# Ordering of the first two weight units' hi/lo split between VectorE and GpSimd

A Trainium2 kernel in raw Bass, reviewed for correctness before it was run.

## The reference

~~~python
import jax, jax.numpy as jnp
from jax import lax
import numpy as np
D_MODEL = 1024
BATCH = 1
SEQ = 512
DEPTH = 1
CHUNK = 128
RET_HEADS = 4
RET_DK = 128
RET_DV = 256
RET_QK_W = RET_HEADS * RET_DK
RET_V_W = RET_HEADS * RET_DV
SGU_GROUPS = 4
SGU_W = 1024
SGU_GW = SGU_W // SGU_GROUPS
D_FF = 2816
CONV_W = 3
ROPE_BASE = 10000.0
EPS = 1e-6
IN_SPLITS = (RET_QK_W, RET_QK_W, RET_V_W, RET_V_W, SGU_W, SGU_W, D_MODEL, D_MODEL)
IN_W = sum(IN_SPLITS)
def _rmsnorm(x, g):
    xf = x.astype(jnp.float32)
    y = xf * lax.rsqrt(jnp.mean(xf * xf, axis=-1, keepdims=True) + EPS)
    return (y * g.astype(jnp.float32)).astype(x.dtype)
def _layernorm(x, g=None, b=None):
    xf = x.astype(jnp.float32)
    mu = jnp.mean(xf, axis=-1, keepdims=True)
    var = jnp.mean(jnp.square(xf - mu), axis=-1, keepdims=True)
    y = (xf - mu) * lax.rsqrt(var + EPS)
    if g is not None:
        y = y * g.astype(jnp.float32) + b.astype(jnp.float32)
    return y.astype(x.dtype)
def _rotary(t):
    S, d = t.shape[1], t.shape[-1]
    half = d // 2
    inv_freq = 1.0 / (ROPE_BASE ** (jnp.arange(half, dtype=jnp.float32) / half))
    ang = jnp.arange(S, dtype=jnp.float32)[:, None] * inv_freq[None, :]
    cos = jnp.cos(ang)[None, :, None, :].astype(t.dtype)
    sin = jnp.sin(ang)[None, :, None, :].astype(t.dtype)
    t1, t2 = t[..., :half], t[..., half:]
    return jnp.concatenate([t1 * cos - t2 * sin, t1 * sin + t2 * cos], axis=-1)
def _to_chunks(t):
    B, S, H, d = t.shape
    return t.reshape(B, S // CHUNK, CHUNK, H, d).transpose(0, 3, 1, 2, 4)
def _from_chunks(t):
    B, H, N, C, d = t.shape
    return t.transpose(0, 2, 3, 1, 4).reshape(B, N * C, H, d)
def _retention_one_direction(q, k, v, log_gamma, strict):
    dt = q.dtype
    idx = jnp.arange(CHUNK, dtype=jnp.float32)
    diff = idx[:, None] - idx[None, :]
    mask = (diff > 0) if strict else (diff >= 0)
    lg = log_gamma[:, None, None]
    dmat = jnp.where(mask[None], jnp.exp(jnp.where(mask, diff, 0.0)[None] * lg), 0.0)
    s = jnp.einsum('bhncd,bhnmd->bhncm', q, k) * dmat[None, :, None].astype(dt)
    intra = jnp.einsum('bhncm,bhnme->bhnce', s, v)
    zeta = jnp.exp((CHUNK - 1.0 - idx)[None, :] * log_gamma[:, None]).astype(dt)
    xi = jnp.exp((idx + 1.0)[None, :] * log_gamma[:, None]).astype(dt)
    decay_c = jnp.exp(CHUNK * log_gamma).astype(dt)[None, :, None, None]
    kv = jnp.einsum('bhnmd,bhnme->nbhde', k, v * zeta[None, :, None, :, None])
    def step(state, kv_n):
        return decay_c * state + kv_n, state
    _, r_prev = lax.scan(step, jnp.zeros_like(kv[0]), kv)
    cross = jnp.einsum('bhncd,nbhde->bhnce', q * xi[None, :, None, :, None], r_prev)
    return intra + cross
def _retention_branch(q, k, v, g, ret_decay_logit, w_ret_o):
    B, S, _ = q.shape
    q = _rotary(q.reshape(B, S, RET_HEADS, RET_DK))
    k = _rotary(k.reshape(B, S, RET_HEADS, RET_DK)) * (RET_DK ** -0.5)
    v = v.reshape(B, S, RET_HEADS, RET_DV)
    log_gamma = jax.nn.log_sigmoid(ret_decay_logit.astype(jnp.float32))
    fwd = _retention_one_direction(_to_chunks(q), _to_chunks(k), _to_chunks(v), log_gamma[0], False)
    qb, kb, vb = (jnp.flip(t, axis=1) for t in (q, k, v))
    bwd = _retention_one_direction(_to_chunks(qb), _to_chunks(kb), _to_chunks(vb), log_gamma[1], True)
    o = _from_chunks(fwd) + jnp.flip(_from_chunks(bwd), axis=1)
    o = _layernorm(o).reshape(B, S, RET_V_W)
    return (o * jax.nn.silu(g)) @ w_ret_o
def _sgu_branch(u, sv, sgu_ln_g, sgu_ln_b, w_spatial, b_spatial, w_sgu_o):
    B, S, _ = u.shape
    u = jax.nn.gelu(u)
    sv = _layernorm(jax.nn.gelu(sv), sgu_ln_g, sgu_ln_b)
    svc = sv.reshape(B, S // CHUNK, CHUNK, SGU_GROUPS, SGU_GW)
    mixed = jnp.einsum('gpq,bnqgc->bnpgc', w_spatial, svc) + b_spatial.T[None, None, :, :, None]
    y = u * mixed.reshape(B, S, SGU_W)
    return y @ w_sgu_o
def _conv_gated_mlp(h, w_up, conv_w, conv_b, w_down):
    hid = h @ w_up
    c = hid.shape[-1]
    hid = lax.conv_general_dilated(
        hid, conv_w.reshape(CONV_W, 1, c), window_strides=(1,),
        padding=((CONV_W // 2, CONV_W // 2),),
        dimension_numbers=('NWC', 'WIO', 'NWC'), feature_group_count=c) + conv_b
    a, b = jnp.split(hid, 2, axis=-1)
    return (jax.nn.gelu(a) * b) @ w_down
def first_inputs(seed: int = 0) -> dict:
    key = jax.random.key(seed)
    ks = jax.random.split(key, 20)
    f32 = jnp.float32
    nrm = lambda k, shape, s: jax.random.normal(k, shape, f32) * s
    gamma0 = 1.0 - 2.0 ** (-5.0 - np.arange(RET_HEADS, dtype=np.float32))
    logit0 = jnp.asarray(np.log(gamma0) - np.log1p(-gamma0), f32)
    return {
        "x": nrm(ks[0], (BATCH, SEQ, D_MODEL), 1.0),
        "g_pre_mix": 1.0 + nrm(ks[1], (D_MODEL,), 0.05),
        "w_in": nrm(ks[2], (D_MODEL, IN_W), D_MODEL ** -0.5),
        "ret_decay_logit": logit0[None, :] + nrm(ks[3], (2, RET_HEADS), 0.1),
        "sgu_ln_g": 1.0 + nrm(ks[4], (SGU_W,), 0.05),
        "sgu_ln_b": nrm(ks[5], (SGU_W,), 0.02),
        "w_spatial": nrm(ks[6], (SGU_GROUPS, CHUNK, CHUNK), CHUNK ** -0.5),
        "b_spatial": nrm(ks[7], (SGU_GROUPS, CHUNK), 0.02),
        "w_ret_o": nrm(ks[8], (RET_V_W, D_MODEL), RET_V_W ** -0.5),
        "w_sgu_o": nrm(ks[9], (SGU_W, D_MODEL), SGU_W ** -0.5),
        "w_out": nrm(ks[10], (D_MODEL, D_MODEL), D_MODEL ** -0.5),
        "g_post_mix": 1.0 + nrm(ks[11], (D_MODEL,), 0.05),
        "g_pre_ffn": 1.0 + nrm(ks[12], (D_MODEL,), 0.05),
        "w_up": nrm(ks[13], (D_MODEL, 2 * D_FF), D_MODEL ** -0.5),
        "conv_w": nrm(ks[14], (CONV_W, 2 * D_FF), CONV_W ** -0.5),
        "conv_b": nrm(ks[15], (2 * D_FF,), 0.02),
        "w_down": nrm(ks[16], (D_FF, D_MODEL), D_FF ** -0.5),
        "g_post_ffn": 1.0 + nrm(ks[17], (D_MODEL,), 0.05),
    }
def first_block(x, g_pre_mix, w_in, ret_decay_logit, sgu_ln_g, sgu_ln_b, w_spatial, b_spatial,
              w_ret_o, w_sgu_o, w_out, g_post_mix, g_pre_ffn, w_up, conv_w, conv_b, w_down,
              g_post_ffn):
    for _ in range(DEPTH):
        h = _rmsnorm(x, g_pre_mix)
        proj = h @ w_in
        q, k, v, g, u, sv, a_ret, a_sgu = jnp.split(proj, list(np.cumsum(IN_SPLITS)[:-1]), axis=-1)
        y_ret = _retention_branch(q, k, v, g, ret_decay_logit, w_ret_o)
        y_sgu = _sgu_branch(u, sv, sgu_ln_g, sgu_ln_b, w_spatial, b_spatial, w_sgu_o)
        merged = jax.nn.sigmoid(a_ret) * y_ret + jax.nn.sigmoid(a_sgu) * y_sgu
        x = x + _rmsnorm(merged @ w_out, g_post_mix)
        h2 = _rmsnorm(x, g_pre_ffn)
        x = x + _rmsnorm(_conv_gated_mlp(h2, w_up, conv_w, conv_b, w_down), g_post_ffn)
    return x
HEAD_DIM = 64
A_HEADS = 8
A_KV_HEADS = 2
IDX_HEADS = 8
IDX_DIM = 64
TOPK_MAX = 256
B_HEADS = 8
B_KV_HEADS = 2
WINDOW = 128
Q_BLOCK = 128
D_FF_2 = 4 * D_MODEL
ROPE_THETA = 10000.0
RMS_EPS = 1e-6
LN_EPS = 1e-6
A_Q = A_HEADS * HEAD_DIM
A_KV = A_KV_HEADS * HEAD_DIM
IDX_Q = IDX_HEADS * IDX_DIM
B_Q = B_HEADS * HEAD_DIM
B_KV = B_KV_HEADS * HEAD_DIM
SPLIT_SIZES = (A_Q, A_KV, A_KV, IDX_Q, IDX_DIM, IDX_HEADS, B_Q, B_KV, B_KV, D_MODEL, D_MODEL)
D_IN = sum(SPLIT_SIZES)
def rmsnorm(x, g):
    xf = x.astype(jnp.float32)
    y = xf * lax.rsqrt(jnp.mean(xf * xf, axis=-1, keepdims=True) + RMS_EPS)
    return (y * g.astype(jnp.float32)).astype(x.dtype)
def layernorm(x, w, b):
    xf = x.astype(jnp.float32)
    mu = jnp.mean(xf, axis=-1, keepdims=True)
    var = jnp.mean(jnp.square(xf - mu), axis=-1, keepdims=True)
    y = (xf - mu) * lax.rsqrt(var + LN_EPS)
    return (y * w.astype(jnp.float32) + b.astype(jnp.float32)).astype(x.dtype)
def rope_tables(L, dim):
    inv = 1.0 / (ROPE_THETA ** (jnp.arange(0, dim, 2, dtype=jnp.float32) / dim))
    ang = jnp.arange(L, dtype=jnp.float32)[:, None] * inv[None, :]
    return jnp.cos(ang), jnp.sin(ang)
def apply_rope(x, cos, sin):
    xf = x.astype(jnp.float32)
    x1, x2 = jnp.split(xf, 2, axis=-1)
    c = cos[None, :, None, :]
    s = sin[None, :, None, :]
    return jnp.concatenate([x1 * c - x2 * s, x2 * c + x1 * s], axis=-1).astype(x.dtype)
def dsa_branch(q, k, v, q_idx, k_idx, w_idx, topk):
    Bn, L, H, dh = q.shape
    G = k.shape[2]
    R = H // G
    nb = L // Q_BLOCK
    kpos = jnp.arange(L)
    k_idx32 = k_idx.astype(jnp.float32)
    scale = HEAD_DIM ** -0.5
    def one_block(i):
        start = i * Q_BLOCK
        qb = lax.dynamic_slice_in_dim(q, start, Q_BLOCK, axis=1)
        qib = lax.dynamic_slice_in_dim(q_idx, start, Q_BLOCK, axis=1)
        wb = lax.dynamic_slice_in_dim(w_idx, start, Q_BLOCK, axis=1)
        qpos = start + jnp.arange(Q_BLOCK)
        s = jnp.einsum('bqhd,bkd->bqhk', qib.astype(jnp.float32), k_idx32)
        score = jnp.einsum('bqhk,bqh->bqk', jax.nn.relu(s), wb.astype(jnp.float32))
        causal = kpos[None, :] <= qpos[:, None]
        score = jnp.where(causal[None], score, -jnp.inf)
        _, sel = lax.top_k(score, topk)
        ks = jax.vmap(lambda kk, ii: kk[ii])(k, sel)
        vs = jax.vmap(lambda vv, ii: vv[ii])(v, sel)
        valid = sel <= qpos[None, :, None]
        qg = qb.reshape(Bn, Q_BLOCK, G, R, dh).astype(jnp.float32)
        logits = jnp.einsum('bqgrd,bqkgd->bqgrk', qg, ks.astype(jnp.float32)) * scale
        logits = jnp.where(valid[:, :, None, None, :], logits, -jnp.inf)
        p = jax.nn.softmax(logits, axis=-1)
        o = jnp.einsum('bqgrk,bqkgd->bqgrd', p, vs.astype(jnp.float32))
        return o.reshape(Bn, Q_BLOCK, H * dh).astype(q.dtype)
    out = lax.map(one_block, jnp.arange(nb))
    return jnp.transpose(out, (1, 0, 2, 3)).reshape(Bn, L, H * dh)
def swa_branch(q, k, v, sinks):
    Bn, L, H, dh = q.shape
    G = k.shape[2]
    R = H // G
    W = WINDOW
    nb = L // W
    qb = q.reshape(Bn, nb, W, G, R, dh).astype(jnp.float32)
    pad = ((0, 0), (W, 0), (0, 0), (0, 0))
    kp = jnp.pad(k, pad).reshape(Bn, nb + 1, W, G, dh)
    vp = jnp.pad(v, pad).reshape(Bn, nb + 1, W, G, dh)
    kb = jnp.concatenate([kp[:, :-1], kp[:, 1:]], axis=2).astype(jnp.float32)
    vb = jnp.concatenate([vp[:, :-1], vp[:, 1:]], axis=2).astype(jnp.float32)
    logits = jnp.einsum('bnqgrd,bnkgd->bngrqk', qb, kb) * (HEAD_DIM ** -0.5)
    rel = jnp.arange(W)[:, None] + W - jnp.arange(2 * W)[None, :]
    kabs = jnp.arange(nb)[:, None] * W - W + jnp.arange(2 * W)[None, :]
    mask = ((rel >= 0) & (rel < W))[None, :, :] & (kabs >= 0)[:, None, :]
    logits = jnp.where(mask[None, :, None, None, :, :], logits, -jnp.inf)
    sink = jnp.broadcast_to(sinks.astype(jnp.float32).reshape(1, 1, G, R, 1, 1), logits.shape[:-1] + (1,))
    p = jax.nn.softmax(jnp.concatenate([logits, sink], axis=-1), axis=-1)[..., :-1]
    o = jnp.einsum('bngrqk,bnkgd->bnqgrd', p, vb)
    return o.reshape(Bn, L, H * dh).astype(q.dtype)
def second_inputs(seed: int = 0) -> dict:
    key = jax.random.key(seed)
    ks = jax.random.split(key, 14)
    f32 = jnp.float32
    nrm = lambda k, shape: jax.random.normal(k, shape, dtype=f32)
    return {
        "x": nrm(ks[0], (BATCH, SEQ, D_MODEL)),
        "attn_norm_w": 1.0 + 0.02 * nrm(ks[1], (DEPTH, D_MODEL)),
        "w_in": nrm(ks[2], (DEPTH, D_MODEL, D_IN)) * D_MODEL ** -0.5,
        "idx_k_norm_w": 1.0 + 0.02 * nrm(ks[3], (DEPTH, IDX_DIM)),
        "idx_k_norm_b": 0.02 * nrm(ks[4], (DEPTH, IDX_DIM)),
        "sinks": 0.5 * nrm(ks[5], (DEPTH, B_HEADS)),
        "w_branch_a": nrm(ks[6], (DEPTH, A_Q, D_MODEL)) * A_Q ** -0.5,
        "w_branch_b": nrm(ks[7], (DEPTH, B_Q, D_MODEL)) * B_Q ** -0.5,
        "w_out": nrm(ks[8], (DEPTH, D_MODEL, D_MODEL)) * D_MODEL ** -0.5,
        "mlp_norm_w": 1.0 + 0.02 * nrm(ks[9], (DEPTH, D_MODEL)),
        "w_up": nrm(ks[10], (DEPTH, D_MODEL, D_FF_2)) * D_MODEL ** -0.5,
        "w_down": nrm(ks[11], (DEPTH, D_FF_2, D_MODEL)) * D_FF_2 ** -0.5,
        "final_norm_w": 1.0 + 0.02 * nrm(ks[12], (D_MODEL,)),
    }
def second_block(x, attn_norm_w, w_in, idx_k_norm_w, idx_k_norm_b, sinks, w_branch_a, w_branch_b,
              w_out, mlp_norm_w, w_up, w_down, final_norm_w):
    Bn, L, _ = x.shape
    topk = min(TOPK_MAX, L // 4)
    cos, sin = rope_tables(L, HEAD_DIM)
    cos_i, sin_i = rope_tables(L, IDX_DIM)
    offsets = [sum(SPLIT_SIZES[:i + 1]) for i in range(len(SPLIT_SIZES) - 1)]
    w_scale = (IDX_HEADS ** -0.5) * (IDX_DIM ** -0.5)
    for l in range(DEPTH):
        h = rmsnorm(x, attn_norm_w[l])
        proj = jnp.einsum('bld,de->ble', h, w_in[l])
        a_q, a_k, a_v, i_q, i_k, i_w, b_q, b_k, b_v, g_a, g_b = jnp.split(proj, offsets, axis=-1)
        a_q = apply_rope(a_q.reshape(Bn, L, A_HEADS, HEAD_DIM), cos, sin)
        a_k = apply_rope(a_k.reshape(Bn, L, A_KV_HEADS, HEAD_DIM), cos, sin)
        a_v = a_v.reshape(Bn, L, A_KV_HEADS, HEAD_DIM)
        i_q = apply_rope(i_q.reshape(Bn, L, IDX_HEADS, IDX_DIM), cos_i, sin_i)
        i_k = layernorm(i_k, idx_k_norm_w[l], idx_k_norm_b[l])
        i_k = apply_rope(i_k[:, :, None, :], cos_i, sin_i)[:, :, 0, :]
        i_w = i_w * w_scale
        o_a = dsa_branch(a_q, a_k, a_v, i_q, i_k, i_w, topk)
        b_q = apply_rope(b_q.reshape(Bn, L, B_HEADS, HEAD_DIM), cos, sin)
        b_k = apply_rope(b_k.reshape(Bn, L, B_KV_HEADS, HEAD_DIM), cos, sin)
        b_v = b_v.reshape(Bn, L, B_KV_HEADS, HEAD_DIM)
        o_b = swa_branch(b_q, b_k, b_v, sinks[l])
        y_a = jnp.einsum('ble,ed->bld', o_a, w_branch_a[l])
        y_b = jnp.einsum('ble,ed->bld', o_b, w_branch_b[l])
        mix = jax.nn.sigmoid(g_a) * y_a + jax.nn.sigmoid(g_b) * y_b
        x = x + jnp.einsum('bld,de->ble', mix, w_out[l])
        h2 = rmsnorm(x, mlp_norm_w[l])
        u = jax.nn.relu(jnp.einsum('bld,df->blf', h2, w_up[l]))
        x = x + jnp.einsum('blf,fd->bld', u * u, w_down[l])
    return rmsnorm(x, final_norm_w)
def setup_inputs(seed=0):
    out = dict(first_inputs(seed))
    for name, value in second_inputs(seed + 1).items():
        if name != "x":
            out[name + "_2"] = value
    return out
def reference(
    x, g_pre_mix, w_in, ret_decay_logit, sgu_ln_g, sgu_ln_b, w_spatial, b_spatial, w_ret_o,
    w_sgu_o, w_out, g_post_mix, g_pre_ffn, w_up, conv_w, conv_b, w_down, g_post_ffn,
    attn_norm_w_2, w_in_2, idx_k_norm_w_2, idx_k_norm_b_2, sinks_2, w_branch_a_2, w_branch_b_2,
    w_out_2, mlp_norm_w_2, w_up_2, w_down_2, final_norm_w_2,
):
    x = first_block(
        x, g_pre_mix, w_in, ret_decay_logit, sgu_ln_g, sgu_ln_b, w_spatial, b_spatial, w_ret_o,
        w_sgu_o, w_out, g_post_mix, g_pre_ffn, w_up, conv_w, conv_b, w_down, g_post_ffn,
    )
    return second_block(
        x, attn_norm_w_2, w_in_2, idx_k_norm_w_2, idx_k_norm_b_2, sinks_2, w_branch_a_2,
        w_branch_b_2, w_out_2, mlp_norm_w_2, w_up_2, w_down_2, final_norm_w_2,
    )
_drawn_inputs = setup_inputs
def setup_inputs(seed=0):
    import zlib
    import numpy as np
    out = dict(_drawn_inputs(seed))
    spreads = {}
    factors = {'sgu_ln_b': 3.733,
     'b_spatial': 4.121,
     'conv_b': 3.042,
     'attn_norm_w_2': 8.0,
     'idx_k_norm_w_2': 8.0,
     'idx_k_norm_b_2': 8.0,
     'sinks_2': 41.012,
     'mlp_norm_w_2': 4.093,
     'final_norm_w_2': 8.05}
    for name, (base, spread) in spreads.items():
        noise = np.random.default_rng([zlib.crc32(name.encode()), seed]).standard_normal(out[name].shape)
        drawn = base * np.exp(spread * noise) if base else spread * noise
        out[name] = __import__('jax').numpy.asarray(drawn.astype(out[name].dtype))
    for name, factor in factors.items():
        out[name] = (out[name] * factor).astype(out[name].dtype)
    return out
~~~

## The kernel before

This version failed with a semaphore race:

~~~text
SemaphoreRace: Pool (I-684) increments semaphore 110:unit_split from 2 to 3 and is not ordered after SP (I-168)'s wait for it >= 2, which can be met by DVE (I-10009) (incremented it to 1), DVE (I-10015) (incremented it to 2) and also by DVE (I-10009) (incremented it to 1) and this update: on hardware the wait may pass after either.
~~~

Parts that the change does not touch are left out, as marked.

~~~python
import concourse.bass as bass
from concourse import mybir
from contextlib import ExitStack
P = 128
D = 1024
S = 512
NT = S // P
KT = D // P
RET_H, RET_DK, RET_DV = 4, 128, 256
SGU_G = 4
FF = 2816
FB = FF // P
FF2 = 4096
HD = 64
HEADS, KV_HEADS = 8, 2
TOPK = min(256, S // 4)
EPS = 1e-6
NEG = -1.0e30
LOWEST = -3.0e38
STRIP = (2 * NT - 1) * P
IN1_G = 2 * RET_H * RET_DK + RET_H * RET_DV
IN1_U = IN1_G + RET_H * RET_DV
# ... lines 23 to 31 left out
IB_W = IN2_BQ - IN2_IQ2
PAIRS = 2 * NT * HEADS
TILE = [0, 1, 2, 3, 3, 2, 1, 0]
GA_IN = 6
GA_PARTS = 4 * (KT - GA_IN)
PARTS = [2 + 4 * n for n in range(GA_PARTS)] + [46 + 3 * n // 2 for n in range(16)]
A_T_AT = [4, 5, 6, 7, 8]
# ... lines 39 to 65 left out
EVENTS = attention_events()
TICKETED = [e for e in EVENTS if has_ticket(*e)]
RETENTION = [("scores", 0), ("scores", 1), ("values", 0), ("scores", 2), ("values", 1),
             ("scores", 3), ("values", 2), ("values", 3)]
TICKETS = [("h1", 8), ("conv_cols", 1), ("spatial_T", 1), ("qkvg", 20), ("qk_T", 8), ("g_end", 4), ("ret", 24), ("sv", 8),
# ... lines 71 to 77 left out
UNITS = [("qkvg", 12), ("sv", 4), ("u", 4), ("a_ret", 4), ("y_ret", 4), ("a_sgu", 4), ("y_sgu", 4),
# ... lines 79 to 88 left out
ROTATING, COLUMN_BANK, VALUES_BANK = 5, 5, 6
# ... lines 90 to 101 left out
BANK = banks()
TURN = [BANK[:t].count(BANK[t]) for t in range(N_TICKETS)]
U0, N_UNITS = starts(UNITS)
UNIT = 2048
GIVEN = [0, *range(U0["out1"], N_UNITS)]
JOINT = {phase: U0[phase] + n - 2 for phase, n in (("out1", 4), ("down1", FB // 2), ("out2", 4), ("down2_1", 8))}
NEXT = {"out1": "up1", "down1": "kv_iq", "out2": "up2_0"}
# ... lines 109 to 117 left out
SLOT, FREE = slot_tables()
# ... lines 119 to 126 left out
B_KV = [T0["b_kv_0"], T0["b_kv_0"] + 1, T0["b_kv_1"], T0["b_kv_1"] + 1]
G_B = [T0["g_b_0"], T0["g_b_1"], T0["g_b_2"]] + [T0["g_b_3"] + n for n in range(5)]
G_A = [T0["g_a"] + c for c in range(GA_IN)] + [column_ticket(0, c) for c in range(GA_IN, KT)]
Y_B = [column_ticket(1, c) for c in range(KT)]
OTB_AT = 40
HI_AT = {1: U0["y_b"], GA_PARTS + 1: U0["y_b"] + 1, GA_PARTS + 9: U0["y_a"]}
# ... lines 133 to 142 left out
ORDER = completion_order()
# ... lines 144 to 155 left out
def two_blocks(nc: bass.Bass, a, out: bass.AP):
    f32 = mybir.dt.float32
    f32r = mybir.dt.float32r
    ALU = mybir.AluOpType
    ACT = mybir.ActivationFunctionType
    ctx = ExitStack()
    with ctx:
        BASE = (nc.sbuf_base + 31) // 32 * 32
        KB = 1024
# ... lines 165 to 182 left out
        A = small0 + 3776 + 832
# ... lines 184 to 259 left out
        m2_hi = at("m2_hi", [P, KT, S], A, f32r)
        oTb_hi = at("oTb_hi", [P, NT, S], 16 * KB, f32r)
        oTb_lo = at("oTb_lo", [P, NT, S], 24 * KB, f32r)
        oTa_hi = at("oTa_hi", [P, NT, S], 32 * KB, f32r)
        oTa_lo = at("oTa_lo", [P, NT, S], 40 * KB, f32r)
        f2_hi = at("f2_hi", [P, 16, S], A, f32r)
        f2_lo = at("f2_lo", [P, 16, S], A + 32 * KB, f32r)
        f2_t = at("f2_t", [P, 4, S], A + 64 * KB)
        out_rows = at("out_rows", [P, NT, D], A + 72 * KB)
        spare_at = {"out1": ((80, 88), (64, 72)), "down1": ((0, 8), (16, 24)), "out2": ((16, 24), (48, 56)),
                    "down2_1": ((0, 8),)}
        spare = {(phase, n): [at(f"{part}_{phase}_{n}", [P, UNIT], A + k * KB, f32r)
                              for part, k in zip(("spare_hi", "spare_lo"), pair)]
                 for phase, pairs in spare_at.items() for n, pair in enumerate(pairs)}
        def slot_of(u):
            s = SLOT[u]
            return (w_hi[:, s, :], w_lo[:, s, :]) if s in (0, 1) else [tile[:, :] for tile in spare[s]]
        ps = ctx.enter_context(nc.psum_tensor("ps", [P, 8, S], f32))
        def sem(name):
            return ctx.enter_context(nc.semaphore(name))
        x_loaded = [sem(f"x_loaded{t}") for t in range(NT)]
        tables_loaded = sem("tables_loaded")
        gains_loaded = sem("gains_loaded")
        raw_loaded = [sem(f"raw_loaded{s}") for s in range(2)]
        unit_hi = sem("unit_hi")
        hi_given = sem("hi_given")
        unit_split = sem("unit_split")
        first_loaded = [sem(f"first_loaded{h}") for h in range(2)]
        first_hi = sem("first_hi")
        idle_set = sem("idle_set")
        ones_set = sem("ones_set")
        gain_made = sem("gain_made")
        tail_squares = sem("tail_squares")
        tail_bias = sem("tail_bias")
        unit_started = sem("unit_started")
        psum_ready = sem("psum_ready")
        evacuated = [sem(f"evacuated{b}") for b in range(8)]
        dve_step = sem("dve_step")
        act_step = sem("act_step")
        eps_set = sem("eps_set")
        zero_set = sem("zero_set")
        rms_made = sem("rms_made")
        x_added = sem("x_added")
        h_made = sem("h_made")
        hi_made = sem("hi_made")
        spatial_b_loaded = sem("spatial_b_loaded")
        ik_gain_loaded = sem("ik_gain_loaded")
        ident_loaded = sem("ident_loaded")
        hot = sem("hot")
        lo_made = sem("lo_made")
        gamma_arg = sem("gamma_arg")
        gamma_exp = sem("gamma_exp")
        decay_arg = sem("decay_arg")
        decay_made = sem("decay_made")
        qk_rotated = sem("qk_rotated")
        o_stats = sem("o_stats")
        o_rms = sem("o_rms")
        o_gated = sem("o_gated")
        sv_stats = sem("sv_stats")
        sv_rms = sem("sv_rms")
        sv_normed = sem("sv_normed")
        centre = sem("centre")
        left = sem("left")
        gelu_made = sem("gelu_made")
        gated = sem("gated")
        f_hi_made = sem("f_hi_made")
        f_made = sem("f_made")
        ik_stats = sem("ik_stats")
        ik_rms = sem("ik_rms")
        i_rotated = sem("i_rotated")
        b_rotated = sem("b_rotated")
        a_rotated = sem("a_rotated")
        probs_made = sem("probs_made")
        sigmoids_made = sem("sigmoids_made")
        sinks_arg = sem("sinks_arg")
        sinks_exp = sem("sinks_exp")
        o2_made = sem("o2_made")
        values_made = sem("values_made")
        pads_zeroed = sem("pads_zeroed")
        squared = sem("squared")
        f2_hi_made = sem("f2_hi_made")
        f2_made = sem("f2_made")
        out_made = sem("out_made")
        stored = sem("stored")
        def bank(t):
            return ps[:, BANK[t], :]
        def await_psum(engine, t, i=0):
            engine.wait_ge(psum_ready, i * 8 + (ORDER[t] + 1))
        def await_evacuated(engine, t, i=0):
            engine.wait_ge(evacuated[BANK[t]], i + (TURN[t] + 1))
        block = ctx.enter_context(nc.Block())
        @block.sync
        def _(sp):
            def load(u, src, k, i=0, per=0):
                if u >= 2 or per:
                    sp.wait_ge(unit_split, i * (2 * per) + 2 * (u - 1))
                if len(src.shape) == 4:
                    dst = raw[:, u % 2, :].rearrange("p (k h n) -> p k h n", k=k, h=2)
                    parts = [(dst[:, :, h, :], src[:, :, h, :]) for h in range(2)]
                else:
                    dst = raw[:, u % 2, 0:k * src.shape[2]].rearrange("p (k n) -> p k n", k=k)
                    parts = [(dst[:, h:h + k // 2, :], src[:, h:h + k // 2, :]) for h in (0, k // 2)]
                for h, (part, of) in enumerate(parts):
                    sp.dma_start(part, of).then_inc(raw_loaded[u % 2] if u else first_loaded[h], 16)
            def load_x(t):
                sp.dma_start(x[:, t, :], a["x"][0, t * P:(t + 1) * P, :]).then_inc(x_loaded[t], 16)
            load_x(0)
            load_x(1)
            def rows(name):
                return a[name].rearrange("(k p) n -> p k n", p=P)
            def wide(name, c, n=512):
                w = rows(name)
                return [w[:, h * 4:h * 4 + 4, c:c + n] for h in range(2)]
            w1 = rows("w_in")
            u = U0["qkvg"]
            first, second = wide("w_in", 0)
            load(u, first, 4)
            load_x(2)
            load_x(3)
            load(u + 1, second, 4)
            for src, dst in ((a["rope1"], rope1), (a["distance"], distance), (a["rope2"], rope2), (a["band"], band)):
                sp.dma_start(dst[:], src).then_inc(tables_loaded, 16)
            sp.dma_start(lg, a["ret_decay_logit"].rearrange("a h -> (a h)").partition_broadcast(P)).then_inc(
                tables_loaded, 16)
            sp.dma_start(sink, a["sinks"][0, :].partition_broadcast(P)).then_inc(tables_loaded, 16)
            sp.dma_start(spatial[:, :, :], a["w_spatial"].rearrange("g p q -> p g q")).then_inc(tables_loaded, 16)
            sp.dma_start(conv_rows[:, 0:3, :], a["conv_w"].rearrange("t (j c) -> j t c", c=P)).then_inc(
                tables_loaded, 16)
            sp.dma_start(conv_rows[:, 3, :], a["conv_b"].rearrange("(j c) -> j c", c=P)).then_inc(tables_loaded, 16)
            for h, src in enumerate(wide("w_in", 512)):
                load(u + 2 + h, src, 4)
            with sp.Fori(1, 3) as i:
                for b in range(2):
                    for h in range(2):
                        load(u + 2 * b + h, w1[:, h * 4:h * 4 + 4, bass.ds(i * 1024 + b * 512, 512)], 4, i, 4)
            for b in range(2):
                for h, src in enumerate(wide("w_in", IN1_SV + b * 512)):
                    load(U0["sv"] + 2 * b + h, src, 4)
            def narrow(phase, name, c, n=4):
                for j in range(n):
                    load(U0[phase] + j, rows(name)[:, :, c + j * 256:c + j * 256 + 256], KT)
            narrow("u", "w_in", IN1_U)
            narrow("a_ret", "w_in", IN1_AR)
            narrow("y_ret", "w_ret_o", 0)
            narrow("a_sgu", "w_in", IN1_AS)
            narrow("y_sgu", "w_sgu_o", 0)
            def long(phase, name, n, row0=0):
                w = rows(name)
                with sp.Fori(0, n // 2) as i:
                    for j in range(2):
                        load(U0[phase] + j, w[:, bass.ds(i * 4 + (row0 + 2 * j), 2), :], 2, i, 2)
                if n % 2:
                    load(U0[phase] + n - 1, w[:, row0 + 2 * n - 2:row0 + 2 * n, :], 2)
            long("out1", "w_out", 4)
            up = a["w_up"].rearrange("(k p) (h j n) -> p k h j n", p=P, h=2, n=P)
            with sp.Fori(0, FB // 2) as i:
                for j in range(2):
                    blocks = up[:, :, :, bass.ds(i * 2 + j, 1), :].rearrange("p k h a n -> p k h (a n)")
                    load(U0["up1"] + j, blocks, KT, i, 2)
            long("down1", "w_down", FB // 2)
            def load_wide2(phase, c, n=512):
                for h, src in enumerate(wide("w_in2", c, n)):
                    load(U0[phase] + h, src, 4)
            load_wide2("kv_iq", IN2_AK)
            load_wide2("iq_ik", IN2_IQ2, IB_W)
            load_wide2("b_q", IN2_BQ)
            load(U0["b_kv"], rows("w_in2")[:, :, IN2_BK:IN2_GA], KT)
            narrow("g_b", "w_in2", IN2_GB)
            load_wide2("a_q", 0)
            narrow("g_a", "w_in2", IN2_GA)
            for phase, name in (("y_b", "w_branch_b"), ("y_a", "w_branch_a")):
                for j in range(2):
                    load(U0[phase] + j, rows(name)[:, :, j * 512:j * 512 + 512], 4)
            long("out2", "w_out2", 4)
            w_up2 = rows("w_up2")
            for half in range(2):
                with sp.Fori(0, 4) as i:
                    for j in range(2):
                        load(U0[f"up2_{half}"] + j,
                             w_up2[:, :, bass.ds(i * 512 + (half * 2048 + j * 256), 256)], KT, i, 2)
                long(f"down2_{half}", "w_down2", 8, 16 * half)
            for t in range(NT - 1):
                sp.wait_ge(out_made, t + 1)
                sp.dma_start(out[0, t * P:(t + 1) * P, :], out_rows[:, t, :]).then_inc(stored, 16)
            sp.wait_ge(out_made, NT)
            sp.dma_start(out[0, S - P:S, 0:D // 2], out_rows[:, NT - 1, 0:D // 2]).then_inc(stored, 16)
            sp.wait_ge(stored, 16 * (NT + 1))
        @block.gpsimd
        def _(pool):
            def split(u, i=0, n=UNIT):
                s = u % 2
                hi, lo = slot_of(u)
                given = u in GIVEN
                if not given:
                    pool.wait_ge(raw_loaded[s], i * 32 + raw_count(u))
                    if u >= 2:
                        pool.wait_ge(unit_started, i * 2 + FREE[u])
                    nc.gpsimd.tensor_tensor(hi[:, 0:n], raw[:, s, 0:n], zero.broadcast_to([P, n]),
                                            ALU.add).then_inc(unit_hi, 1)
                pool.wait_ge(hi_given if given else unit_hi, i * 2 + hi_count(u))
                for half in range(2):
                    c = slice(half * n // 2, (half + 1) * n // 2)
                    nc.gpsimd.tensor_tensor(lo[:, c], raw[:, s, c], hi[:, c].bitcast(f32),
                                            ALU.subtract).then_inc(unit_split, 1)
            def split_all(u, end):
                if u % 2:
                    split(u)
                    u += 1
                with pool.Fori(0, (end - u) // 2) as i:
                    for s in range(2):
                        split(u + s, i)
                if (end - u) % 2:
                    split(end - 1)
            nc.gpsimd.memset(zero, 0.0).then_inc(zero_set, 1)
            pool.wait_ge(zero_set, 1)
            split(1)
            split_all(2, U0["out1"])
            for u in range(U0["out1"], U0["up1"]):
                split(u)
            split_all(U0["up1"] + 2, JOINT["down1"])
            for u in range(JOINT["down1"], U0["kv_iq"]):
                split(u)
            await_psum(pool, T0["h3"] - 1)
            zeroed = Count(pool, pads_zeroed)
            for pads in (kT_a, kT_b):
                for unused, half in ((slice(HD, P), 0), (slice(0, HD), 1)):
                    zeroed.wait()
                    zeroed.up(nc.gpsimd.memset(pads[unused, half, :], 0.0))
            zeroed.wait()
            split_all(U0["g_b"] + 2, U0["out2"])
            for u in range(U0["out2"], U0["up2_0"]):
                split(u)
            split_all(U0["up2_0"] + 2, JOINT["down2_1"])
            for u in range(JOINT["down2_1"], N_UNITS):
                split(u)
        @block.tensor
        def _(pe):
            h_in = Count(pe, h_made)
            def claim(t, i=0):
                if TURN[t]:
                    pe.wait_ge(evacuated[BANK[t]], i + TURN[t])
            def three(dst, a_hi, a_lo, b_hi, b_lo, start, stop):
                first = nc.tensor.matmul(dst, a_hi, b_hi, start=start, stop=False)
                nc.tensor.matmul(dst, a_hi, b_lo, start=False, stop=False)
                return first, nc.tensor.matmul(dst, a_lo, b_hi, start=False, stop=stop)
            def weights(u, k, n, i=0, per=0, wait=True):
                if wait:
                    pe.wait_ge(unit_split, i * (2 * per) + 2 * (u + 1))
                pair = slot_of(u + per)
                return [w[:, 0:k * n].rearrange("p (k n) -> p k n", k=k) for w in pair]
            def first_two_T(u, t, phase):
                for half in range(2):
                    for tt in (2 * half, 2 * half + 1):
                        await_h(phase, tt)
                    tok = slice(half * S // 2, (half + 1) * S // 2)
                    for c in range(4):
                        hi, lo = weights(u + c // 2, KT, 256, wait=half == 0 and c % 2 == 0)
                        if half == 0:
                            if c % 2:
                                h_transposes(phase, 2 + c // 2)
                            claim(t + c)
                        cc = slice(c % 2 * P, (c % 2 + 1) * P)
                        for kk in range(KT):
                            first, last = three(ps[:, BANK[t + c], tok], hi[:, kk, cc], lo[:, kk, cc],
                                                hT_hi[:, kk, tok], hT_lo[:, kk, tok], kk == 0, kk == KT - 1)
                            if half == 0 and c % 2 == 0 and kk == 0:
                                first.then_inc(unit_started, 1)
                        if half == 1:
                            last.then_inc(psum_ready, 1)
            def column(u, t, k, n, c, r_hi, r_lo, i=0, per=0, ready=None):
                hi, lo = weights(u, k, n, i, per, wait=c == 0)
                claim(t, i)
                for kk in range(k):
                    if ready:
                        ready(kk)
                    cc = slice(c * P, (c + 1) * P)
                    first, last = three(bank(t), hi[:, kk, cc], lo[:, kk, cc], r_hi[:, kk, :],
                                        r_lo[:, kk, :], kk == 0, kk == k - 1)
                    if c == 0 and kk == 0:
                        first.then_inc(unit_started, 1)
                last.then_inc(psum_ready, 1)
            def unit_T(u, t, k, n, r_hi, r_lo, i=0, per=0, ready=None):
                for c in range(n // P):
                    column(u, t + c, k, n, c, r_hi, r_lo, i, per, None if c else ready)
            def first_unit(t):
                h_transposes("h1", 0)
                h_transposes("h1", 1)
                warm(T0["h1"] + 4, 6)
                hi, lo = weights(0, 4, 512, wait=False)
                for tt in range(NT):
                    await_h("h1", tt)
                    claim(t + tt)
                    tok = slice(tt * P, (tt + 1) * P)
                    for kk in range(4):
                        if tt == 0 and kk % 2 == 0:
                            pe.wait_ge(unit_split, 1 + kk // 2)
                        first, last = three(bank(t + tt), hT_hi[:, kk, tok], hT_lo[:, kk, tok], hi[:, kk, :],
                                            lo[:, kk, :], kk == 0, False)
                        if tt == 0 and kk == 0:
                            first.then_inc(unit_started, 1)
                        if tt == 1 and kk % 2:
                            h_transposes("h1", 2 + kk // 2)
                table_transposes()
            def unit_N(u, t, k, n, k0, start, stop, i=0, per=0, tiles=range(NT)):
                for tt in tiles:
                    if tt == tiles[0]:
                        hi, lo = weights(u, k, n, i, per, wait=tt == 0)
                    if start:
                        claim(t + tt, i)
                    tok = slice(tt * P, (tt + 1) * P)
                    for kk in range(k):
                        first, last = three(ps[:, BANK[t + tt], 0:n], hT_hi[:, k0 + kk, tok],
                                            hT_lo[:, k0 + kk, tok], hi[:, kk, :], lo[:, kk, :],
                                            start and kk == 0, stop and kk == k - 1)
                        if tt == 0 and kk == 0:
                            first.then_inc(unit_started, 1)
                    if stop:
                        last.then_inc(psum_ready, 1)
            def unit_L(u, t, k0, l_hi, l_lo, start, stop, ready):
                hi, lo = weights(u, 2, D)
                for kk in range(2):
                    ready(k0 + kk)
                for tt in range(NT):
                    tok = slice(tt * P, (tt + 1) * P)
                    for half in range(2):
                        if start:
                            claim(t + 2 * tt + half)
                        for kk in range(2):
                            cc = slice(half * 512, half * 512 + 512)
                            first, last = three(bank(t + 2 * tt + half), l_hi[:, k0 + kk, tok],
                                                l_lo[:, k0 + kk, tok], hi[:, kk, cc], lo[:, kk, cc],
                                                start and kk == 0, stop and kk == 1)
                            if tt == 0 and half == 0 and kk == 0:
                                first.then_inc(unit_started, 1)
                        if stop:
                            last.then_inc(psum_ready, 1)
            def last_two_L(u, t, k0, l_hi, l_lo, ready, phase):
                both = [weights(u + j, 2, D, wait=j == 1) for j in range(2)]
                for kk in range(4):
                    ready(k0 + kk)
                for tt in range(NT):
                    tok = slice(tt * P, (tt + 1) * P)
                    for half in range(2):
                        cc = slice(half * 512, half * 512 + 512)
                        for kk in range(4):
                            hi, lo = both[kk // 2]
                            first, last = three(bank(t + 2 * tt + half), l_hi[:, k0 + kk, tok], l_lo[:, k0 + kk, tok],
                                                hi[:, kk % 2, cc], lo[:, kk % 2, cc], False, kk == 3)
                            if tt == 0 and half == 0 and kk % 2 == 0:
                                first.then_inc(unit_started, 1)
                        last.then_inc(psum_ready, 1)
                        if phase and half == 0 and tt >= 2:
                            h_transposes(phase, tt - 2)
            def long(phase, n, l_hi, l_lo, ready, after=None):
                for j in range(n - 2):
                    unit_L(U0[phase] + j, T0[phase], 2 * j, l_hi, l_lo, j == 0, False, ready)
                if phase in JOINT:
                    last_two_L(U0[phase] + n - 2, T0[phase], 2 * n - 4, l_hi, l_lo, ready, after)
                else:
                    for j in range(n - 2, n):
                        unit_L(U0[phase] + j, T0[phase], 2 * j, l_hi, l_lo, False, j == n - 1, ready)
            def transposes(t, blocks, width=P):
                claim(t)
                for n, src in enumerate(blocks):
                    k = src.shape[0]
                    last = nc.tensor.transpose(ps[:, BANK[t], n * width:n * width + width], src, ident[0:k, 0:k])
                last.then_inc(psum_ready, 1)
            def h_transposes(phase, tt):
                h_in.take()
                for half in range(2):
                    transposes(T0[phase] + 2 * tt + half,
                               [h_rows[:, 4 * half + n, tt * P:(tt + 1) * P] for n in range(4)])
            def warm(t, n):
                for _ in range(n):
                    nc.tensor.matmul(bank(t), idle[:, 0:P], idle[:, P:P + S], start=True, stop=True)
            def await_h(phase, tt):
                for half in range(2):
                    await_evacuated(pe, T0[phase] + 2 * tt + half)
            def narrow(phase, r_hi, r_lo, ready=None):
                for j in range(4):
                    unit_T(U0[phase] + j, T0[phase] + 2 * j, KT, 256, r_hi, r_lo, ready=ready if j == 0 else None)
            def wide(phase, n=512):
                for h in range(2):
                    unit_N(U0[phase] + h, T0[phase], 4, n, 4 * h, h == 0, h == 1)
            def table_transposes():
                pe.wait_ge(tables_loaded, 16 * 9)
                transposes(T0["conv_cols"], [conv_rows[:, n, :] for n in range(4)], 2 * FB)
                transposes(T0["spatial_T"], [spatial[:, g, :] for g in range(SGU_G)])
            pe.wait_ge(idle_set, 1)
            warm(T0["h1"] + 5, 10)
            pe.wait_ge(gains_loaded, 16)
            pe.wait_ge(ones_set, 1)
            for half in range(2):
                nc.tensor.matmul(ps[:, 6 + half, :], gain[0:1, 1, 0:P], gain[0:1, 0, half * S:half * S + S],
                                 start=True, stop=True).then_inc(gain_made, 1)
            warm(T0["h1"] + 5, 6)
            pe.wait_ge(ident_loaded, 16)
            first_unit(T0["qkvg"])
            unit_N(U0["qkvg"] + 1, T0["qkvg"], 4, 512, 4, False, True)
            for n in range(1, 6):
                if n == 5:
# ... lines 661 to 866 left out
        FIRST_STEPS = [("B", 0), ("B", 1), ("W", 0), ("C", 0), ("W", 1), ("C", 1), ("B", 2), ("B", 3), ("C", 2),
                       ("C", 3)]
        STEPS = [("A", 0), ("B", 0), ("A", 1), ("C", 0), ("B", 1), ("A", 2), ("C", 1), ("B", 2),
# ... lines 870 to 1207 left out
        def _(dve):
# ... lines 1209 to 1214 left out
            V = nc.vector
            def boundary(kind, tin, tout, post, pre):
                for which, tt in steps(kind):
# ... lines 1218 to 1243 left out
                    elif which == "W":
                        dve.wait_ge(hi_given if tt else first_hi, 1)
                        half = slice(tt * UNIT // 2, (tt + 1) * UNIT // 2)
                        V.tensor_tensor(w_lo[:, 0, half], raw[:, 0, half], w_hi[:, 0, half].bitcast(f32),
                                        ALU.subtract).then_inc(unit_split, 1)
                    elif which == "B" and tout is None and tt == NT - 1:
                        dve.wait_ge(tail_squares, 1)
# ... lines 1251 to 1283 left out
            def low(u, n=UNIT):
                hi, lo = slot_of(u)
                dve.wait_ge(hi_given, hi_count(u))
                for c in (slice(0, n // 2), slice(n // 2, n)):
                    V.tensor_tensor(lo[:, c], raw[:, u % 2, c], hi[:, c].bitcast(f32),
                                    ALU.subtract).then_inc(unit_split, 1)
            V.memset(idle[:, :].bitcast(f32), 0.0).then_inc(idle_set, 1)
            V.memset(eps, EPS).then_inc(eps_set, 1)
# ... lines 1292 to 1669 left out
_INS = {"x": "x", "g_pre_mix": "g_pre_mix", "w_in": "w_in", "ret_decay_logit": "ret_decay_logit",
# ... lines 1671 to 1678 left out
_LAYERED = {"attn_norm", "w_in2", "ik_norm_w", "ik_norm_b", "w_branch_a", "w_branch_b", "w_out2",
# ... lines 1680 to 1692 left out
def kernel(**inputs):
# ... lines 1694 to 1699 left out
    def declare(name, array):
        arrays[f"in_{name}"] = array
        a[name] = nc.dram_tensor(f"in_{name}", array.shape, _mybir.dt.from_np(array.dtype),
# ... lines 1703 to 1709 left out
    out = nc.dram_tensor("out", (1, S, D), _mybir.dt.float32, kind="ExternalOutput").ap()
# ... lines 1711 to 1714 left out
~~~

## The change

Each weight unit is loaded raw and split into a high part and a low residue, and `unit_split` counts the finished halves for the loader and TensorE. Unit 0's residue is made by VectorE in two early "W" steps, and GpSimd makes the residue of unit 1. The change has GpSimd wait until both halves of unit 0 are counted before it writes and counts its own halves. Every threshold on `unit_split` then again stands for one fixed set of finished halves.

~~~diff
--- before.py
+++ after.py
@@ -456,8 +456,10 @@
                         pool.wait_ge(unit_started, i * 2 + FREE[u])
                     nc.gpsimd.tensor_tensor(hi[:, 0:n], raw[:, s, 0:n], zero.broadcast_to([P, n]),
                                             ALU.add).then_inc(unit_hi, 1)
                 pool.wait_ge(hi_given if given else unit_hi, i * 2 + hi_count(u))
+                if u == 1:
+                    pool.wait_ge(unit_split, 2)
                 for half in range(2):
                     c = slice(half * n // 2, (half + 1) * n // 2)
                     nc.gpsimd.tensor_tensor(lo[:, c], raw[:, s, c], hi[:, c].bitcast(f32),
                                             ALU.subtract).then_inc(unit_split, 1)
~~~

## The check

The check is the build for the chip, then a run in the instruction-level simulator with its race detector on. The run must end, and the outputs must be finite and agree with the reference within bounds. The ways it can end:

A. it passes
B. a data race: two accesses to the same memory (SBUF, PSUM or DRAM) that nothing orders, a PSUM bank conflict among them
C. a semaphore race: a wait that different increments can meet, or an increment or clear that is not ordered with a wait and can change what the wait sees
D. deadlock or hang: instructions wait on each other for ever, whether the build finds the cycle, the simulator stops, or the run times out
E. NaN or inf turns up in an output or on the way
F. wrong values: finite, but they differ from the reference by more than the check allows
G. a read of memory that was never written or still holds another tile's data, or an access out of bounds
H. the build refuses the kernel: no space, an operand or instruction that the hardware rules do not allow, or a check of the builder such as low-precision accumulation
I. the chip stops the program with an error

## The review, before the run

**`unit_split` at start-up (highest risk).** Before the change, two engines could raise it with nothing between them. VectorE's W0 and W1 give 1 and 2, and GpSimd's `split(1)` gives 3 and 4. SP's load of unit 2 waits for `2 * (u - 1)` = 2, so one VectorE half plus one GpSimd half could have released it.

`pool.wait_ge(unit_split, 2)` now stands before both GpSimd increments. Only W0 and W1 can meet that wait, because GpSimd's own increments follow it and the visible later VectorE increments, in `low`, belong to much later units. Both VectorE increments therefore precede GpSimd's 2→3, and that update cannot replace W1 in any earlier wait.

- SP, unit 2: `>= 2` means W0 and W1. It then overwrites `raw[:, 0, :]`, whose readers are unit 0's hi makers and W0/W1. The W steps wait on `first_hi` and `hi_given`, so the readers are finished.
- TensorE `first_unit`: `pe.wait_ge(unit_split, 1 + kk // 2)` waits for 1, then 2. W0 covers columns 0:1024, which is kk 0 and 1 at 512 columns each. W1 covers kk 2 and 3.
- TensorE unit 1 waits for 4 and SP's load of unit 3 waits for 4. Both mean W0, W1 and the two GpSimd halves.
- SP `Fori`, i=1, u=0: 8 − 2 = 6, which is unit 2 finished. This agrees with GpSimd's program order.

**Deadlock.** GpSimd now depends on VectorE reaching W1. `FIRST_STEPS` puts B0, B1, W0 and C0 ahead of it. C0 presumably needs only TensorE's first transposes, which come before any wait on unit 1. W0 and W1 need unit 0's hi halves, fed by `first_loaded`. None of this needs `split(1)`. The earlier report also shows VectorE bringing the count to 2 before GpSimd's update, so the wait should cost little or no time.

**Loop trips.** `u == 1` is true only in the direct `split(1)` call. `split_all(2, ...)` starts at 2, and unrolled bodies use larger `u`. The threshold has no loop term and needs none.

**`unit_hi`, `raw_loaded`.** The new wait follows the hi write, so these counts do not change. Unit 3's DMA on `raw_loaded[1]` is released at 4, after `split(1)` consumed the first 32.

**Slots.** Unit 2 writes slot 0 after `unit_started` reaches `FREE[2]`. That should be unit 1's start, after unit 0's matmuls, though the table is not shown. Slot 1 has no earlier user before unit 1.

**Shapes, dtypes, numerics.** No operand changes. It is one more standalone wait of a form already used in this function, so a build refusal is unlikely.

**Least trusted place.** The later VectorE/GpSimd hand-overs on the same semaphore deserve the least trust. GpSimd splits up to `U0["up1"]`, `low` presumably takes the next two units, and GpSimd resumes at `U0["up1"] + 2`. Such a hand-over recurs at `g_b` and `up2_0`.

With slots 0 and 1 alternating, hi of unit u waits for unit u−1 to start. TensorE starts u−1 only at `unit_split >= 2u`, so the increments are chained. The spare slots weaken this. SP's load of up1+2 needs only up1 split, and a slot freed when up1 starts does not by itself order GpSimd after `low(up1 + 1)`.

`slot_tables`, the ScalarE code and the call sites of `low` are not shown, so this chain cannot be closed line by line. The change does not touch it, and the reported fault concerned only the first units. The earlier run may have stopped before reaching these hand-overs.

Chances: A 70%, B 6%, C 13%, D 3%, E 1%, F 4%, G 1%, H 1%, I 1%.

Forecast: A.

## The result

The version deadlocked.

~~~text
DeadlockException: Deadlock detected!
simulate(): machine quiescent with 21 timeline(s) still parked — deadlock:
  core 0 I-10142: parked on SemWait { wait: SyncWait { sync_type: semaphore, id: 120, ant_name: Some("psum_ready"), wait_mode: sem_ge_imm, wait_value: Some(43), wait_reg: None }, receive_overhead_ns: 7 }
  core 0 I-10144: parked on DeviceAcquire { device: Engine { engine: DVE, component: WAIT_STAGE }, role: OTHER, parts: DeviceParts { mask: 65535, mode: 0 } }
  core 0 I-10146: parked on DeviceAcquire { device: Engine { engine: DVE, component: WAIT_STAGE }, role: OTHER, parts: DeviceParts { mask: 65535, mode: 0 } }
  core 0 I-10148: parked on DeviceAcquire { device: Engine { engine: DVE, component: WAIT_STAGE }, role: OTHER, parts: DeviceParts { mask: 65535, mode: 0 } }
  core 0 I-10152: parked on DeviceAcquire { device: Engine { engine: DVE, component: WAIT_STAGE }, role: OTHER, parts: DeviceParts { mask: 65535, mode: 0 } }
  core 0 I-1114: parked on SemWait { wait: SyncWait { sync_type: semaphore, id: 110, ant_name: Some("unit_split"), wait_mode: sem_ge_imm, wait_value: Some(10), wait_reg: None }, receive_overhead_ns: 12 }
  core 0 I-12318: parked on SemWait { wait: SyncWait { sync_type: semaphore, id: 110, ant_name: Some("unit_split"), wait_mode: sem_ge_reg, wait_value: None, wait_reg: Some("SP_tmp_204") }, receive_overhead_ns: 0 }
  core 0 I-12363: parked on SemWait { wait: SyncWait { sync_type: semaphore, id: 106, ant_name: Some("raw_loaded0"), wait_mode: sem_ge_reg, wait_value: None, wait_reg: Some("Pool_tmp_694") }, receive_overhead_ns: 8 }
  core 0 I-12425: parked on DeviceAcquire { device: Engine { engine: Activation, component: WAIT_STAGE }, role: OTHER, parts: DeviceParts { mask: 65535, mode: 0 } }
  core 0 I-8536: parked on SemWait { wait: SyncWait { sync_type: semaphore, id: 120, ant_name: Some("psum_ready"), wait_mode: sem_ge_imm, wait_value: Some(19), wait_reg: None }, receive_overhead_ns: 8 }
  core 0 I-8538: parked on DeviceAcquire { device: Engine { engine: Activation, component: WAIT_STAGE }, role: OTHER, parts: DeviceParts { mask: 65535, mode: 0 } }
  core 0 I-8540: parked on DeviceAcquire { device: Engine { engine: Activation, component: WAIT_STAGE }, role: OTHER, parts: DeviceParts { mask: 65535, mode: 0 } }
  core 0 I-8542: parked on DeviceAcquire { device: Engine { engine: Activation, component: WAIT_STAGE }, role: OTHER, parts: DeviceParts { mask: 65535, mode: 0 } }
  core 0 I-8544: parked on DeviceAcquire { device: Engine { engine: Activation, component: WAIT_STAGE }, role: OTHER, parts: DeviceParts { mask: 65535, mode: 0 } }
[cut]
~~~

## The repair

A later version passed the same check. Against the failing version:

~~~diff
--- before.py
+++ after.py
@@ -354,19 +354,19 @@
                 if u >= 2 or per:
                     sp.wait_ge(unit_split, i * (2 * per) + 2 * (u - 1))
                 if len(src.shape) == 4:
                     dst = raw[:, u % 2, :].rearrange("p (k h n) -> p k h n", k=k, h=2)
                     parts = [(dst[:, :, h, :], src[:, :, h, :]) for h in range(2)]
                 else:
                     dst = raw[:, u % 2, 0:k * src.shape[2]].rearrange("p (k n) -> p k n", k=k)
                     parts = [(dst[:, h:h + k // 2, :], src[:, h:h + k // 2, :]) for h in (0, k // 2)]
                 for h, (part, of) in enumerate(parts):
-                    sp.dma_start(part, of).then_inc(raw_loaded[u % 2] if u else first_loaded[h], 16)
+                    sp.dma_start(part, of).then_inc(raw_loaded[u % 2] if u or per else first_loaded[h], 16)
             def load_x(t):
                 sp.dma_start(x[:, t, :], a["x"][0, t * P:(t + 1) * P, :]).then_inc(x_loaded[t], 16)
             load_x(0)
             load_x(1)
             def rows(name):
                 return a[name].rearrange("(k p) n -> p k n", p=P)
             def wide(name, c, n=512):
                 w = rows(name)
                 return [w[:, h * 4:h * 4 + 4, c:c + n] for h in range(2)]
~~~

## Why

**The fault is in the loader.** It lies in a line that the change did not touch:

`sp.dma_start(part, of).then_inc(raw_loaded[u % 2] if u else first_loaded[h], 16)`

The test `if u` is meant to pick out unit 0, whose two DMA halves have their own semaphores. But inside a loop `u` is a base, to which each trip adds `i * per`. In the `qkvg` loop, `with sp.Fori(1, 3) as i:`, the call is `load(u + 2 * b + h, ..., 4, i, 4)` with `u = U0["qkvg"]` = 0. The real unit is 4·i + 2b + h, and the Python argument is 0 for b = h = 0. Units 4 and 8 therefore raise `first_loaded[0]` and `first_loaded[1]` instead of `raw_loaded[0]`.

**Counts for raw slot 0.** Each load is two DMAs of 16.
- Unit 2 is loaded before the loop with argument 2 and brings `raw_loaded[0]` to 32.
- Unit 4 (i = 1, argument 0) waits for `unit_split` ≥ 8 − 2 = 6. It loads the data but adds nothing to `raw_loaded[0]`.
- Unit 5 (argument 1) waits for 8 and raises `raw_loaded[1]`.
- Unit 6 (argument 2) waits for 8 + 2 = 10.

GpSimd's `split_all(2, U0["out1"])` handles units 2 and 3 in trip 0, and units 4 and 5 in trip 1. For unit 4 it waits at `pool.wait_ge(raw_loaded[s], i * 32 + raw_count(u))`. That is 32 + 32 = 64, taking `raw_count(2)` as unit 2's own 32.

**The cycle.** In SP's code, unit 4's load comes before unit 6's. In GpSimd's code, unit 4's split comes before any later increment of `unit_split`. The count stands at 8: two from VectorE for unit 0 and six from GpSimd for units 1 to 3.

GpSimd waits for `raw_loaded[0]` ≥ 64. It stands at 32, and the next increment in code order is unit 6's load. SP, at unit 6, waits for `unit_split` ≥ 10, which unit 4's split was to supply.

**The message agrees.**
- I-12363 waits on `raw_loaded0` through a `Pool_tmp` register.
- I-12318 waits on `unit_split` through an `SP_tmp` register.
- I-1114 waits for `unit_split` ≥ 10. By `2 * (u + 1)` that is TensorE's wait for unit 4.
- The `psum_ready` waits for 43 and 19 are consequences, since TensorE raises that semaphore. The `WAIT_STAGE` entries queue behind parked instructions.

**The change under review.** `pool.wait_ge(unit_split, 2)` did not cause this. It is satisfied before unit 1 is split, and TensorE could not have reached unit 4 otherwise. The repair keeps the wait and the later version passes. The loader line was the same in the version before, whose run was reported for the race at unit 2, an earlier point. Whether that version would have hung here is not run.

**The repair.** The only functional edit is `if u or per`. Inside a loop `per` is nonzero, so argument 0 selects `raw_loaded[0]`. Unit 4 then brings it to 64, unit 6 to 96 and unit 8 to 128, and GpSimd's thresholds can be met. Unit 0 itself, called with `per` = 0, still uses `first_loaded`. This is a cure: the missing increments now arrive.

**Not settled.** The two register values are not printed; they follow from the count above, in which `raw_count(2)` = 32 is inferred, since `raw_count` is not shown. The list of parked timelines is cut.

## On a chip

Yes, it would hang on a chip too: the unit 4 transfer completes but raises the wrong semaphore, so GpSimd and SP wait on each other for ever. This rests on the code's increment counts and on the Trainium skill's page "Debugging Trainium Hangs", which lists an unsatisfiable set of semaphore waits among the causes of kernel hangs.

## The review in hindsight

The review had the decisive pair of values in hand. It wrote "SP `Fori`, i=1, u=0: 8 − 2 = 6, which is unit 2 finished" and checked only the wait of that call. A few lines further on, `load` tests `u` = 0 in `raw_loaded[u % 2] if u else first_loaded[h]`, which sends unit 4's completion to unit 0's semaphores. The wait's own guard, `if u >= 2 or per:`, already allows for loop calls with a small `u`. The selector has no such term.

The step that closed the matter was "**`unit_hi`, `raw_loaded`.** The new wait follows the hi write, so these counts do not change." Unchanged was taken as correct. It then counted `raw_loaded[1]` for one unit and never counted `raw_loaded[0]`. Setting units 2, 4 and 6 against `i * 32 + raw_count(u)` shows the gap in GpSimd's second trip.

The deadlock paragraph stopped at W1, and the least-trusted place was put at much later hand-overs. Its remark that the earlier run may have stopped early was sound, but it was not applied to the first loop after unit 2.

The analysis of the new wait itself was right: the race did not return, and the passing version keeps the wait.

## What to carry to other kernels

When a helper takes a unit number and also serves loop bodies, evaluate every test on that number for the loop's first argument: a special case for unit 0 also catches the call with argument 0 in every trip of a loop whose base is 0. Count each semaphore's increments against its waits over at least two trips, for each buffer slot separately. After a fix for an early race, trace the code beyond the point where the earlier run was reported, because the reported fault says nothing about what follows it.
